# A change to a kernel

A Trainium2 kernel in raw Bass. Each change is traced through the code before it is run; then its result is given, and at the end why.

## The inputs

From the reference program:

~~~python
D_MODEL = 2048
BATCH = 1
SEQ = 256
DEPTH = 1
POOL_WIDTH = D_MODEL // 2
POOL_WINDOWS = (2, 4, 8, 16)
N_POOL_GROUPS = len(POOL_WINDOWS)
POOL_GROUP = POOL_WIDTH // N_POOL_GROUPS
N_Q_HEADS = 16
N_KV_HEADS = 4
GROUP = N_Q_HEADS // N_KV_HEADS
HEAD_DIM = D_MODEL // N_Q_HEADS
NSA_WIDTH = N_Q_HEADS * HEAD_DIM
KV_WIDTH = N_KV_HEADS * HEAD_DIM
CMP_BLOCK = 32
CMP_STRIDE = 16
CMP_HIDDEN = 2 * HEAD_DIM
SEL_BLOCK = 64
N_SEL = 16
WINDOW = 512
Q_BLOCK = 128
ROPE_THETA = 10000.0
EPS = 1e-6
NEG = -1e30
FORCE = 1e6
N_BRANCHES = 2
IN_SPLITS = (POOL_WIDTH, POOL_WIDTH, NSA_WIDTH, KV_WIDTH, KV_WIDTH, KV_WIDTH, KV_WIDTH,
             KV_WIDTH, KV_WIDTH, NSA_WIDTH, 3 * N_Q_HEADS)
D_IN = sum(IN_SPLITS)
FOX_HEADS = 8
FOX_HEAD_DIM = 128
FOX_WIDTH = FOX_HEADS * FOX_HEAD_DIM
ATTN_BLOCK = 128
MLSTM_HEADS = 4
MLSTM_QK_DIM = 128
MLSTM_V_DIM = 256
MLSTM_QK_WIDTH = MLSTM_HEADS * MLSTM_QK_DIM
MLSTM_V_WIDTH = MLSTM_HEADS * MLSTM_V_DIM
MLSTM_CONV = 4
def setup_inputs(seed=0):
    out = dict(first_inputs(seed))
    for name, value in second_inputs(seed + 1).items():
        if name != "x":
            out[name + "_2"] = value
    return out
def setup_inputs(seed=0):
    import zlib
    import numpy as np
    out = dict(_drawn_inputs(seed))
    spreads = {}
    factors = {'cmp_pe_k': 8.0,
     'cmp_pe_v': 3.001,
     'b_merge': 22.689,
     'mlstm_conv_b_2': 6.068,
     'mlstm_i_bias_2': 64.0,
     'fox_out_norm_w_2': 9.419,
     'mlstm_out_norm_w_2': 9.397,
     'norm2_w_2': 9.888,
     'final_norm_w_2': 7.703}
    for name, (base, spread) in spreads.items():
        noise = np.random.default_rng([zlib.crc32(name.encode()), seed]).standard_normal(out[name].shape)
        drawn = base * np.exp(spread * noise) if base else spread * noise
        out[name] = __import__('jax').numpy.asarray(drawn.astype(out[name].dtype))
    for name, factor in factors.items():
        out[name] = (out[name] * factor).astype(out[name].dtype)
    return out
~~~

## The kernel

This version passes the check below. Parts that the changes do not touch are left out, as marked.

~~~python
from contextlib import ExitStack
import numpy as np
import concourse.bass as bass
from concourse import mybir
ALU = mybir.AluOpType
ACT = mybir.ActivationFunctionType
AX = mybir.AxisListType
F32 = mybir.dt.float32
F32R = mybir.dt.float32r
U32 = mybir.dt.uint32
P = 128
T = 256
TB = T // P
D = 2048
KC = D // P
# ... lines 16 to 18 left out
RING = 4
SLOT = 2048
# ... lines 21 to 23 left out
HQ, HKV, DH = 16, 4, 128
# ... lines 25 to 28 left out
FH = 8
MH, MV = 4, 256
PH, NK, TOPK = 8, 128, 16
# ... lines 32 to 56 left out
FIRST_PARAMS = 128 + KC
NARROW = {"narrow1": 48, "narrow2": ROW_AT[2] + MH}
# ... lines 59 to 65 stand in the diff
          ("pek", CB), ("pev", CB), ("convw", 32), ("convb", 8), ("fbias", 1), ("ibias", 1), ("mfbias", 1),
          ("keysT", 2 * NK), ("cone", 1), ("fnwk", KC), ("tokens", 8)]
# ... lines 68 to 87 left out
def fills_per_bank(name, n):
    if name in ("in_t", "gn", "nsa_out", "in2_t", "wq", "peer_u"):
        return (n,) * 4
    if name in ("in_u", "merge"):
# ... lines 92 to 99 stand in the diff
def earlier_fills():
    at, out = [1] * 4, {}
    for name, n in PHASES:
        out[name] = tuple(at)
        at = [a + f for a, f in zip(at, fills_per_bank(name, n))]
    return out
def build_two_blocks(nc, x, stream, cmpw, params, stage1, mixw_in, fnw1, fnw, gates_dram, acts_dram, out):
# ... lines 107 to 109 left out
    B0 = earlier_fills()
    S0 = split_pairs()
    with ExitStack() as ctx:
# ... lines 113 to 116 left out
        bank = [ctx.enter_context(nc.psum_tensor(f"bank{b}", [P, 512], F32)) for b in range(8)]
        raw = [sb(f"raw{s}", [P, SLOT]) for s in range(2)]
        whi = [sb(f"whi{s}", [P, SLOT], F32R) for s in range(2)]
        wlo = [sb(f"wlo{s}", [P, SLOT], F32R) for s in range(2)]
        xres = sb("xres", [P, TB, D])
        hT2 = sb("hT2", [P, KC, 2, T], F32R)
        hTh, hTl = hT2[:, :, 0, :], hT2[:, :, 1, :]
# ... lines 124 to 139 left out
        def column(weight, k):
            return prm(weight, k, k + 1) if isinstance(weight, str) else weight[:, k:k + 1]
        ident = prm("ident")
# ... lines 143 to 186 left out
        conv = region(12288, 2048).rearrange("p (j t) -> p j t", t=T)
# ... lines 188 to 190 left out
        knat = region(21504, 512).rearrange("p (h d) -> p h d", h=MH)
        av = [region(22016, 264), region(24712, 264)]
        CN = region(22280, 4 * 264).rearrange("p (h e) -> p h e", h=MH)
        Dm = region(23336, 256).rearrange("p (a s) -> p a s", a=2)
        Sm = region(23592, 256).rearrange("p (a s) -> p a s", a=2)
        SmT = region(23848, 256).rearrange("p (a s) -> p a s", a=2)
# ... lines 197 to 239 left out
        mst = st[:, 144:160].rearrange("p (a c) -> p a c", a=2)
# ... lines 241 to 246 left out
        raw_free = [sem(f"raw_free{s}") for s in range(2)]
        hi_ready = [sem(f"hi_ready{s}") for s in range(2)]
        slot_used = [sem(f"slot_used{s}") for s in range(2)]
        hTh_part, hTl_part = sem("hTh_part"), sem("hTl_part")
# ... lines 251 to 256 left out
        bank_free = [sem(f"bank_free{b}") for b in range(4)]
# ... lines 258 to 279 left out
        merged_ready, x1_ready, x2_ready, fnw1_in = (sem(n) for n in (
# ... lines 281 to 288 left out
        (f_scores, f_read, f_max, f_exp, f_T, f_copied, f_o, f_oread) = (sem(n) for n in (
            "f_scores", "f_read", "f_max", "f_exp", "f_T", "f_copied", "f_o", "f_oread"))
        (m_scores, m_max, m_exp, m_sm, m_T, m_copied, m_num, m_read) = (sem(n) for n in (
            "m_scores", "m_max", "m_exp", "m_sm", "m_T", "m_copied", "m_num", "m_read"))
# ... lines 293 to 300 left out
        dve_step, act_step, pool_step = sem("dve_step"), sem("act_step"), sem("pool_step")
        def stepper(eng, s):
            n = [0]
            def step(ins):
                n[0] += 1
                ins.then_inc(s, 1)
                eng.wait_ge(s, n[0])
# ... lines 308 to 310 left out
        def consumed(name, i, s):
            return i * 2 + (G0[name][0] + s // 2 + 1)
        def rounded(name, i, s):
# ... lines 314 to 321 stand in the diff
            return i * 2 + (s // 2 + 1)
        def bc(ap, shape):
            return ap.to_broadcast(shape)
        block = ctx.enter_context(nc.Block())
        @block.sync
        def _(sp):
            for b in range(TB):
                sp.dma_start(xres[:, b, :], x[0, b * P:(b + 1) * P, :]).then_inc(x_block[b], 16)
            sp.dma_start(par[:, 0:FIRST_PARAMS], params[:, 0:FIRST_PARAMS]).then_inc(few_params, 16)
            for s in range(2):
                sp.dma_start(raw[s][:], stream[s]).then_inc(slot_full[s], 16)
            sp.dma_start(par[:, FIRST_PARAMS:], params[:, FIRST_PARAMS:]).then_inc(params_in, 16)
            sp.dma_start(region(stage1_at, n_stage1), stage1).then_inc(stage1_in, 16)
            with sp.Fori(1, PAIRS) as g:
                for s in range(2):
                    sp.wait_ge(raw_free[s], g)
                    sp.dma_start(raw[s][:], stream[g * 2 + s]).then_inc(slot_full[s], 16)
            sp.wait_ge(raw_free[0], PAIRS)
            sp.dma_start(raw[0][:], fnw.partition_broadcast(P)).then_inc(fnw_in, 16)
# ... lines 341 to 347 left out
        def _(pe):
            mm = nc.tensor.matmul
            def turn_piece(n, f):
                if n % 2:
                    pe.wait_ge(x1_ready if n == 1 else x2_ready, TB * (f // 2 + 1))
                elif f % 4 == 0:
                    pe.wait_ge(xn_ready, 2 * n + f // 2 + 2)
                if f >= turn_again(n, f):
                    pe.wait_ge(hTl_part, 8 * n + f - turn_again(n, f) + 1)
# ... lines 357 to 363 stand in the diff
                    turn_piece(n, f)
            def parts_of(n):
                return lambda k: pe.wait_ge(hTl_part, 8 * n + k // 2 + 1)
            def t_slot(name, i, s, between=None, order=range(KC), ready=None):
                b, t = s // 2, s % 2
                if t == 0:
                    pe.wait_ge(bank_free[b], i + B0[name][b])
                pe.wait_ge(raw_free[t], consumed(name, i, s))
                for at, k in enumerate(order):
                    if ready is not None:
                        ready(at)
                    ks = slice(k * P, (k + 1) * P)
                    for n, (w, x_) in enumerate(((whi, hTh), (whi, hTl), (wlo, hTh))):
                        last = mm(bank[b][:, t * T:(t + 1) * T], w[t][:, ks], x_[:, k, :],
                                  start=(at == 0 and n == 0), stop=(at == KC - 1 and n == 2))
                    if at == KC - 1:
                        last.then_inc(slot_used[t], 1)
                    if between is not None:
                        between(k)
# ... lines 383 to 414 left out
            def row_slot(to, s, t, low_parts, beside=False):
                for n, (x_, w) in enumerate(((hTh, whi), (hTl, whi), (hTh, wlo))):
                    if n == 2:
                        low_parts()
                    for kk in range(4):
                        k = 4 * s + kk
                        if beside and n == 0 and kk == 2:
                            pe.wait_ge(branch_split, 8 + 2)
                        src = (ghi, glo, ghi)[n] if beside and kk < 2 else x_
                        for b in range(TB):
# ... lines 425 to 441 stand in the diff
                        pe.wait_ge(bank_free[2 * h + b], i + B0[name][2 * h + b])
                    for s in range(RING):
                        t = s % 2
                        if before is not None:
                            before(i, h, s)
                        pe.wait_ge(hi_ready[t], i * 4 + rounded(name, h, s))
                        row_slot(bank[2 * h:2 * h + 2], s, t, lambda: pe.wait_ge(raw_free[t], i * 4 + consumed(name, h, s)),
                                 name == "out1" and (i, h, s) == (0, 0, 0))
# ... lines 450 to 457 left out
            def narrow(name, dst):
                n = NARROW[name]
                for t in range(2):
                    pe.wait_ge(raw_free[t], consumed(name, 0, t))
# ... lines 462 to 563 left out
            units = HQ * TB
# ... lines 565 to 619 left out
            def last_features(n):
                def ready(k):
# ... lines 622 to 648 left out
            def fox_scores(u):
                h, qb = divmod(u, TB)
                a, nk = u % 2, (qb + 1) * P
                if u >= 2:
                    pe.wait_ge(f_read, u - 1)
                mm(bank[4 + a][:, 0:nk], pT[:, FQ0 + h, qb * P:(qb + 1) * P], pT[:, FK0 + h, 0:nk],
                   start=True, stop=False)
                mm(bank[4 + a][:, 0:nk], bc(ident[:, h:h + 1], [P, P]), rows[:, 7, 0:nk],
                   start=False, stop=True).then_inc(f_scores, 1)
            def fox_turn(u):
                qb, a = u % TB, u % 2
                pe.wait_ge(f_exp, u + 1)
                if u >= 2:
                    pe.wait_ge(f_copied, u - 1)
                for k in range(qb + 1):
                    last = nc.tensor.transpose(bank[6 + a][:, k * P:(k + 1) * P], SP2[:, a, k * P:(k + 1) * P], ident)
                last.then_inc(f_T, 1)
            def fox_values(u):
                h, qb = divmod(u, TB)
                a = u % 2
                pe.wait_ge(f_copied, u + 1)
                if u >= 2:
                    pe.wait_ge(f_oread, u - 1)
                for k in range(qb + 1):
                    last = mm(bank[2 + a][:, 0:DH], PT2[:, a, k * P:(k + 1) * P],
                              vN2[:, h // 4, k, (h % 4) * DH:(h % 4 + 1) * DH], start=(k == 0), stop=(k == qb))
                last.then_inc(f_o, 1)
            units = FH * TB
            pe.wait_ge(nat_copied, 1)
            pe.wait_ge(q_ready, 1)
            for b in range(2, 4):
                pe.wait_ge(bank_free[b], B0["in2_m"][b])
            fox_scores(0)
# ... lines 682 to 699 stand in the diff
                if u >= 2:
                    pe.wait_ge(m_sm, u - 1)
                cs = slice(c * P, (c + 1) * P)
                mm(bank[4 + a][:, 0:P], conv[:, h, cs], conv[:, 4 + h, cs], start=True, stop=True)
                mm(bank[4 + a][:, P:2 * P], bc(ident[:, h:h + 1], [P, P]), rows[:, 9, cs],
                   start=True, stop=True).then_inc(m_scores, 1)
            def m_turn(u):
                a = u % 2
                pe.wait_ge(m_sm, u + 1)
                if u >= 2:
                    pe.wait_ge(m_copied, u - 1)
                if u >= MH + 2:
                    pe.wait_ge(m_read, u - 1)
                nc.tensor.transpose(bank[6 + a][:, 0:P], Sm[:, a, :], ident).then_inc(m_T, 1)
            def m_values(u):
                c, h = divmod(u, MH)
                a = u % 2
                pe.wait_ge(m_copied, u + 1)
                if u >= 2:
                    pe.wait_ge(m_read, u - 1)
                if c == 1:
                    mm(bank[2 + a][:, MV:2 * MV], conv[:, h, P:2 * P], CN[:, h, 0:MV], start=True, stop=True)
                    mm(bank[6 + a][:, P:P + 1], conv[:, h, P:2 * P], CN[:, h, MV:MV + 1], start=True, stop=True)
                else:
                    pe.wait_ge(C_copied, h + 1)
                mm(bank[2 + a][:, 0:MV], SmT[:, a, :], vN2[:, 2 + h // 2, c, (h % 2) * MV:(h % 2 + 1) * MV],
                   start=True, stop=True).then_inc(m_num, 1)
            def m_state(h):
                pe.wait_ge(av_ready, h + 1)
                if h >= 2:
# ... lines 730 to 768 stand in the diff
                    pe.wait_ge(scale_ready, 2)
                pe.wait_ge(bank_free[hp % 4], B0["wq"][hp % 4] + hp // 4 + 1)
                if hp >= 4:
                    pe.wait_ge(qs_copied, hp - 3)
                for b in range(TB):
                    last = mm(bank[4 + hp % 4][:, b * NK:(b + 1) * NK], qT3[:, hp, b * P:(b + 1) * P],
# ... lines 775 to 823 left out
        def _(act):
            step = stepper(act, act_step)
            A = nc.scalar.activation
            def split(name, i, s):
                t = s % 2
                act.wait_ge(slot_full[t], loaded(name, i, s))
                act.wait_ge(slot_used[t], rounded(name, i, s))
                w = 8 * NARROW[name] if name in NARROW else SLOT
                A(whi[t][:, 0:w], raw[t][:, 0:w], ACT.Copy).then_inc(hi_ready[t], 1)
            def phase(name, after, lo=0, hi=None, started=False, ahead=None):
# ... lines 834 to 841 left out
                for s in range(RING):
                    if s + 1 < RING:
                        split(name, lo + n - 1, s + 1)
                    elif ahead is not None:
                        split(ahead, lo + n if ahead == name else 0, 0)
                    after(n - 1, s)
            def high_parts(n, weight, pieces=range(8)):
# ... lines 849 to 855 stand in the diff
                A(out, in_, ACT.Sqrt).then_inc(rt_done, 1)
            def keep(i, s):
                pass
            def phase_n(name, dst, between=None, started=False, ahead=None, scale=1.0):
                def evac(g):
                    act.wait_ge(slot_used[1], multiplied(name, g, 3))
                    A(dst[:, g, 0, :], bank[2 * (g % 2)][:], ACT.Copy, scale=scale).then_inc(bank_free[2 * (g % 2)], 1)
# ... lines 863 to 994 left out
            units = HQ * TB
# ... lines 996 to 1089 left out
            for n in range(1, 4 * RING):
# ... lines 1091 to 1094 left out
                if n == 2:
# ... lines 1096 to 1098 left out
                    A(token_scale[:], bank[4][:, 0:T], ACT.Copy).then_inc(scale_ready, 1)
# ... lines 1100 to 1109 left out
            act.wait_ge(rstd2_ready, 1)
            phase_n("in2_v", vN2, gate_rows, started=True, ahead="in2_m", scale=rstd2[:, 0:1])
# ... lines 1112 to 1119 stand in the diff
                    if name == "in2_n" and s == 3:
                        act.wait_ge(slot_used[1], multiplied(name, i, 3))
                        if i < 2:
                            A(vN2[:, 2 + i, 0, :], bank[0][:], ACT.Copy, scale=rstd2[:, 0:1]).then_inc(bank_free[0], 1)
                        else:
                            for b in range(TB):
                                A(vN2[:, 2 + i, b, :], bank[b][:], ACT.Tanh,
                                  scale=half_rstd2[:, b:b + 1]).then_inc(bank_free[b], 1)
# ... lines 1128 to 1131 left out
            A(natc[:, 0:36], bank[4][:, 0:36], ACT.Copy).then_inc(nat_copied, 1)
            def fox_square(u):
                h, qb = divmod(u, TB)
                act.wait_ge(f_oread, u + 1)
# ... lines 1136 to 1144 left out
            def fox_copy(u):
# ... lines 1146 to 1149 left out
                A(PT2[:, a, 0:n], bank[6 + a][:, 0:n], ACT.Copy).then_inc(f_copied, 1)
            units = FH * TB
            fox_exp(0)
            mix_split(MIX_FIRST)
            for u in range(units):
                mix_evac(u + MIX_FIRST - 1)
                mix_split(u + MIX_FIRST + 1)
                fox_copy(u)
                if u + 1 < units:
                    fox_exp(u + 1)
                if u == CONV_UNIT + 8:
                    act.wait_ge(conv_done, 8)
# ... lines 1162 to 1169 stand in the diff
                A(Dm[:, a, :], Dm[:, a, :], ACT.Exp, bias=mst[:, a, 1:2])
                A(mst[:, a, 3:5], mst[:, a, 1:3], ACT.Exp).then_inc(m_exp, 1)
            def m_copy(u):
                a = u % 2
                act.wait_ge(m_T, u + 1)
                if u >= 2:
                    act.wait_ge(m_num, u - 1)
                A(SmT[:, a, :], bank[6 + a][:, 0:P], ACT.Copy).then_inc(m_copied, 1)
            def cell_square(c, h):
                at = MH * c + h
                act.wait_ge(cells, CELL_AT[c][h])
# ... lines 1181 to 1188 stand in the diff
                mix_evac(n - 1)
                mix_split(n + 1)
                if u >= units - 2:
                    m_copy(u)
                if u + 1 < units:
                    m_exps(u + 1)
                if u < units - 2:
# ... lines 1196 to 1201 left out
                    cell_square(0, 0)
                    cell_square(0, 1)
# ... lines 1204 to 1226 stand in the diff
                else:
                    split("wq", 0, n - 4 * RING)
# ... lines 1229 to 1236 stand in the diff
            root(2, rt, msq)
            rows_of = scores.rearrange("p (b u) n -> p b u n", b=TB)
# ... lines 1239 to 1354 left out
        def _(pool):
# ... lines 1356 to 1368 left out
            for c in range(2 * NG):
# ... lines 1370 to 1380 left out
                nc.gpsimd.tensor_tensor(u, bufs[1 - a][:, PAD:], u, ALU.subtract).then_inc(pooled, 1)
                pool.wait_ge(pooled, c + 1)
            pool.wait_ge(zero_rows, 1)
            for j in range(NK):
                if j >= 2:
                    pool.wait_ge(zeroed[j % 2], 16 * (j // 2))
# ... lines 1387 to 1392 stand in the diff
                    for b in range(TB):
                        nc.gpsimd.indirect_dma_start(
# ... lines 1395 to 1398 left out
            for c in range(4):
                cs = slice(c * 512, (c + 1) * 512)
                pool.wait_ge(x3_ready, c + 1)
                nc.gpsimd.tensor_tensor(weighted[:, 0, cs], xres[:, 0, cs], raw[0][:, cs], ALU.mult).then_inc(x3_weighted[0], 1)
        @block.vector
        def _(dve):
# ... lines 1405 to 1410 left out
            def scaled(n, src, scale):
                for h in range(2):
                    for b in range(TB):
                        at = slice(h * 1024, (h + 1) * 1024)
                        V.tensor_scalar(scr_of[n][:, b * D:(b + 1) * D][:, at], src(b)[:, at], scale[:, b:b + 1], None,
                                        ALU.mult).then_inc(xn_ready, 1)
            def low_parts(n, weight, pieces=range(8)):
# ... lines 1418 to 1424 stand in the diff
            def split(name, i, s):
                t = s % 2
                dve.wait_ge(hi_ready[t], rounded(name, i, s))
                w = 8 * NARROW[name] if name in NARROW else SLOT
                V.tensor_tensor(wlo[t][:, 0:w], raw[t][:, 0:w], whi[t][:, 0:w].bitcast(F32),
                                ALU.subtract).then_inc(raw_free[t], 1)
# ... lines 1431 to 1473 left out
            def evac_n(name, dst, between=None, ahead=None, scale=None):
                def evac(g):
                    dve.wait_ge(slot_used[1], multiplied(name, g, 3))
                    if scale is None:
                        last = V.tensor_copy(dst[:, g, 1, :], bank[2 * (g % 2) + 1][:])
                    else:
                        last = V.tensor_scalar(dst[:, g, 1, :], bank[2 * (g % 2) + 1][:], scale, None, ALU.mult)
                    last.then_inc(bank_free[2 * (g % 2) + 1], 1)
                phase_n(name, evac, between, True, ahead)
            def weigh_x1(g):
                gs = slice(g * 512, (g + 1) * 512)
                for b in range(TB):
# ... lines 1486 to 1497 stand in the diff
            for b in range(TB):
                dve.wait_ge(x_block[b], 16)
            scaled(0, lambda b: xres[:, b, :], rstd)
            dve.wait_ge(few_params, 16)
            low_parts(0, "norm1")
# ... lines 1503 to 1608 left out
            units = HQ * TB
# ... lines 1610 to 1696 left out
            def last_branches(_, s):
# ... lines 1698 to 1701 left out
                if s == 3:
                    dve.wait_ge(branch_high, 9)
                    V.tensor_tensor(glo[:], gate0[:, 0:2, :], ghi[:].bitcast(F32), ALU.subtract).then_inc(branch_split, 1)
# ... lines 1705 to 1708 left out
            split("out1", 0, 1)
            sum_branch(3, 3)
            weigh_branch(3, 1)
            for n, j in enumerate((4, 5, 6, 7, 0)):
# ... lines 1713 to 1719 stand in the diff
                step(V.tensor_scalar(sums2[:, 0:2], sums2[:, 0:2], 1.0 / D, EPS, ALU.mult, ALU.add))
# ... lines 1721 to 1797 left out
            def gate_rows(g, s):
# ... lines 1799 to 1835 left out
                elif (g, s) == (2, 2):
                    V.tensor_copy(rows[0:4, 10, 0:P], rows[0:4, 8, 0:P])
                    V.tensor_scalar(rows[0:4, 10, P:T], rows[0:4, 8, P:T], rowst[0:4, 2:3], None, ALU.add)
                    V.tensor_tensor(rowst[0:4, 1:2], bl, rowst[0:4, 2:3], ALU.subtract).then_inc(a_ready, 1)
            evac_n("in2_v", vN2, gate_rows, "in2_m", rstd2[:, 1:2])
# ... lines 1841 to 1848 stand in the diff
                    if name == "in2_m" and s % 2 == 1:
                        b = s // 2
                        dve.wait_ge(slot_used[1], multiplied(name, i, s))
# ... lines 1852 to 1854 left out
                    if name == "in2_n" and s == 3 and i < 2:
                        dve.wait_ge(slot_used[1], multiplied(name, i, 3))
# ... lines 1857 to 1859 left out
            for b in range(4):
                dve.wait_ge(bank_free[b], B0["in2_v"][b])
            V.tensor_scalar(pT[:, FQ0:FQ0 + 8, :], pT[:, FQ0:FQ0 + 8, :], SCALE, None, ALU.mult).then_inc(q_ready, 1)
# ... lines 1863 to 1876 left out
            def fox_out(u):
                h, qb = divmod(u, TB)
                a = u % 2
                dve.wait_ge(f_exp, u + 1)
                step(V.reciprocal(rz[:, a, 0:1], sums[:, a, 0:1]))
                dve.wait_ge(f_o, u + 1)
                V.tensor_scalar(scr2[:, qb, h * DH:(h + 1) * DH], bank[2 + a][:, 0:DH], rz[:, a, 0:1], None,
                                ALU.mult).then_inc(f_oread, 1)
            units = FH * TB
            fox_mask(0)
            mix_split(MIX_FIRST)
            for u in range(units):
# ... lines 1889 to 1894 left out
                if 0 <= u - CONV_UNIT < 8:
                    if u == CONV_UNIT:
                        dve.wait_ge(bank_free[0], B0["in2_m"][0] + 1)
                        dve.wait_ge(bank_free[1], B0["in2_m"][1] + 1)
                    elif u == CONV_UNIT + 4:
                        dve.wait_ge(bank_free[0], B0["in2_n"][0])
                        dve.wait_ge(bank_free[1], B0["in2_n"][1])
                    convolve(u - CONV_UNIT)
# ... lines 1903 to 1909 stand in the diff
                dve.wait_ge(m_scores, u + 1)
# ... lines 1911 to 1917 left out
                V.tensor_tensor(mst[:, a, 2:3], g_col, mst[:, a, 0:1], ALU.subtract).then_inc(m_max, 1)
            def m_weigh(u):
                a = u % 2
                dve.wait_ge(m_exp, u + 1)
                if u >= 2:
                    dve.wait_ge(m_T, u - 1)
                V.tensor_tensor_reduce(Sm[:, a, :], bank[4 + a][:, 0:P], Dm[:, a, :], 1.0, 0.0, ALU.mult, ALU.add,
                                       mst[:, a, 5:6]).then_inc(m_sm, 1)
            def m_out(u):
                c, h = divmod(u, MH)
                a = u % 2
                dve.wait_ge(m_num, u + 1)
                dve.wait_ge(m_sm, u + 1)
                if c == 1:
                    step(V.tensor_scalar(numt[:, a, :], bank[2 + a][:, MV:2 * MV], mst[:, a, 4:5], None, ALU.mult))
                    V.scalar_tensor_tensor(out=mst[:, a, 5:6], in0=bank[6 + a][:, P:P + 1], scalar=mst[:, a, 4:5],
                                           in1=mst[:, a, 5:6], op0=ALU.mult, op1=ALU.add)
                    step(V.tensor_tensor(numt[:, a, :], bank[2 + a][:, 0:MV], numt[:, a, :], ALU.add))
                else:
                    step(V.tensor_copy(numt[:, a, :], bank[2 + a][:, 0:MV]))
                step(V.tensor_scalar(mst[:, a, 6:7], mst[:, a, 5:6], -1.0, None, ALU.mult))
                step(V.tensor_tensor(mst[:, a, 6:7], mst[:, a, 6:7], mst[:, a, 5:6], ALU.max))
                step(V.tensor_tensor(mst[:, a, 6:7], mst[:, a, 6:7], mst[:, a, 3:4], ALU.max))
                step(V.reciprocal(mst[:, a, 7:8], mst[:, a, 6:7]))
                V.tensor_scalar(scr2[:, c, 1024 + h * MV:1024 + (h + 1) * MV], numt[:, a, :], mst[:, a, 7:8], 0.5,
                                ALU.mult, ALU.mult).then_inc(m_read, 1)
            def tanh_made(g):
                for b in range(TB):
                    dve.wait_ge(bank_free[b], B0["in2_n"][b] + 3 + g)
            def gate_cells(c, h, n):
                dve.wait_ge(m_read, MH * c + h + n)
# ... lines 1949 to 1951 left out
            def m_scaled(h):
                a_col = natc[:, 32 + h:33 + h]
                V.tensor_scalar(av[h % 2][:, 0:MV], vN2[:, 2 + h // 2, 0, (h % 2) * MV:(h % 2 + 1) * MV], a_col, None, ALU.mult)
                V.tensor_copy(av[h % 2][:, MV:MV + 1], a_col).then_inc(av_ready, 1)
            def m_state(h):
                dve.wait_ge(C_ready, h + 1)
                V.tensor_copy(CN[:, h, 0:MV + 1], bank[2 + h % 2][:, 0:MV + 1]).then_inc(C_copied, 1)
            units = MH * TB
            for b in range(2):
                dve.wait_ge(bank_free[b], B0["in2_n"][b] + 2)
# ... lines 1962 to 1967 stand in the diff
                if u + 1 < units:
                    m_mask(u + 1)
                    m_weigh(u + 1)
                if u + 1 < MH:
                    m_scaled(u + 1)
                if u < MH:
                    m_state(u)
                mix_split(n + 1)
# ... lines 1976 to 1983 stand in the diff
                m_out(u)
# ... lines 1985 to 1987 left out
                if u in (2, 3):
                    fa = scr2[:, u - 2, 0:1024].rearrange("p (h e) -> p h e", h=FH)
                    V.tensor_tensor(fa, fa, bc(hrt[:, u - 2, 0:8].unsqueeze(2), [P, FH, DH]), ALU.mult).then_inc(xn_ready, 1)
                if u == 3:
                    tanh_made(0)
# ... lines 1993 to 1998 stand in the diff
                    gate_cells(1, 3, 1)
            dve.wait_ge(head_sq, FH * TB + units)
            V.tensor_scalar(hss[:, :, 8:12], hss[:, :, 8:12], 1.0 / MV, EPS, ALU.mult, ALU.add).then_inc(head_ms, 1)
            dve.wait_ge(head_rt, 2)
            step(V.reciprocal(hrt[:, :, 8:12], hrt[:, :, 8:12]))
# ... lines 2004 to 2022 stand in the diff
                elif n == 4 * RING:
                    split("wq", 0, 0)
                    low_parts(3, "norm3", range(4, 6))
                    add_out2(3)
# ... lines 2027 to 2035 left out
            dve.sem_inc(rstd3_ready, 1)
# ... lines 2037 to 2052 left out
            def key_rows(hp):
                dve.wait_ge(qs_copied, hp + 1)
                rows_ = [(scores[:, 2 * PH * b + hp, :], topv[:, b, hp, :], topi[:, b, hp, :]) for b in range(TB)]
# ... lines 2056 to 2104 left out
            def scale_acts():
                pair = act_in.rearrange("p (j t) -> p j t", t=T)
# ... lines 2107 to 2185 left out
def cols_t(w):
    k, n = w.shape
    return w.reshape(k // P, P, n // P, P).transpose(2, 1, 0, 3).reshape(n // P, P, k)
def cols_n(w):
    n = w.shape[1]
    return w.reshape(4, 4, P, n // 512, 512).transpose(3, 0, 2, 1, 4).reshape(n // 512 * 4, P, SLOT)
def on_partitions(v):
    return v.reshape(-1, P).T
def layout(i):
# ... lines 2195 to 2215 left out
    stream = np.concatenate([
        *(cols_t(w) for w in (kcr, vcr, ks, kw, q)), cols_n(vs), cols_n(vw), halves(gb3),
        *(cols_t(w) for w in (gn, u, gp)), cols_t(i["w_merge"][0]).reshape(8, 4, P, D)[list(MERGE_ORDER)].reshape(32, P, D), pool_out,
# ... lines 2219 to 2225 stand in the diff
    def rot(pos):
        ang = (pos.astype(f)[None, :] * inv[:, None]).astype(f)
# ... lines 2228 to 2279 left out
~~~

## The check

Each version is built for the chip and then run in the instruction-level simulator with its race detector on. The run must end, and the outputs must be finite and agree with the reference within bounds. A version can fail by a data race, a semaphore race, a deadlock, NaN or inf, wrong values, a read of memory that it has not written, or a refusal by the build. The simulator fills memory that was never written with NaN and refuses most reads of bytes that still belong to an earlier tile.

## Change 1, to the kernel above

~~~diff
--- before.py
+++ after.py
@@ -59,7 +59,12 @@
 MIX = [("in2_m", i, s) for i in range(2) for s in range(RING)] + [("in2_n", g, s) for g in range(4) for s in range(RING)]
 MIX_FIRST = 2
 CELL_AT = ((1, 1, 4, 4), (2, 3, 5, 6))
-CONV_UNIT = 5
+CONV_UNIT = 4
+OUT2 = [(0, 0), (0, 1), (1, 0), (1, 1), (0, 2), (0, 3), (1, 2), (1, 3), *((g, s) for g in (2, 3) for s in range(RING))]
+OUT2_BANKS = ((0, 1), (4, 5), (2, 3), (0, 1))
+CELL_BANKS = (6, 7, 2, 3)
+ADDED_AT = {OUT2.index((g, 3)) + 1: g for g in range(3)}
+SQUARED_AT = {n + 2 + b: (b, g) for n, g in ADDED_AT.items() for b in range(TB)}
 PARAMS = [("ident", 128), ("norm1", KC), ("mask", 256), ("cos", 256), ("sin", 256), ("ccos", NC4), ("csin", NC4),
           ("cmask", TB * NCMP), ("cvalid", TB * NCMP), ("iota", 128),
           ("norm2", KC), ("norm3", KC), ("mixnorm", KC), ("pscale", 8), ("bmerge", 32),
@@ -92,8 +97,10 @@
         return (2 * n, 2 * n, 0, 0)
     if name in ("in2_m", "in2_n"):
         return (n, n, 0, 0)
-    if name in ("in_n", "out1", "in2_v", "out2"):
+    if name in ("in_n", "out1", "in2_v"):
         return (n // 2,) * 4
+    if name == "out2":
+        return tuple(sum(b in pair for pair in OUT2_BANKS) for b in range(4))
     if name == "pool_out":
         return (n,) * 4
     return (0,) * 4
@@ -314,8 +321,11 @@
             return i * 2 + (S0[name] + s // 2 + 1)
         def multiplied(name, i, s):
             return i * 2 + (S0[name] + s // 2 + 2)
-        def turn_bank(n, f):
-            return bank[f % 2] if n == 2 and f < 4 else bank[4 + f % 4]
+        def turn_at(n, k):
+            f = k // 2
+            if n == 2 and f < 4:
+                return bank[4 + k % 4][:, T:2 * T]
+            return bank[CELL_BANKS[f - 4] if n == 2 else 4 + f % 4][:, k % 2 * T:k % 2 * T + T]
         def turn_again(n, f):
             return 2 if n == 2 and f < 4 else 8 if n == 2 else 4
         def acts(i, s):
@@ -357,7 +367,7 @@
                 for c in range(4):
                     k, b = 2 * f + c // 2, c % 2
                     rows_ = xres[:, b, k * P:(k + 1) * P] if n % 2 else scr_of[n][:, b * D + k * P:b * D + (k + 1) * P]
-                    last = nc.tensor.transpose(turn_bank(n, f)[:, c * P:(c + 1) * P], rows_, ident)
+                    last = nc.tensor.transpose(turn_at(n, k)[:, b * P:(b + 1) * P], rows_, ident)
                 last.then_inc(turned, 1)
             def turn_norm(n):
                 for f in range(8):
@@ -425,17 +435,34 @@
                             last = mm(to[b][:], src[:, k, b * P:(b + 1) * P], w[t][:, kk * 512:(kk + 1) * 512],
                                       start=(k == 0 and n == 0), stop=(k == KC - 1 and n == 2))
                 last.then_inc(slot_used[t], 1)
-            def pair_slot(name, g, s):
+            def pair_slot(name, g, s, beside=None):
                 if s == 0:
                     for b in range(TB):
                         pe.wait_ge(bank_free[b], g + B0[name][b])
                 t = s % 2
                 pe.wait_ge(hi_ready[t], rounded(name, g, s))
-                row_slot(bank[0:2], s, t, lambda: pe.wait_ge(raw_free[t], consumed(name, g, s)))
-            def mix_slot(n):
-                if n < len(MIX):
-                    name, i, s = MIX[n]
-                    (t_slot if name == "in2_m" else pair_slot)(name, i, s)
+                def low_parts():
+                    pe.wait_ge(raw_free[t], consumed(name, g, s))
+                    if beside is not None:
+                        beside()
+                row_slot(bank[0:2], s, t, low_parts)
+            def mix_slot(n, beside=None):
+                if n >= len(MIX):
+                    out2_slot(n - len(MIX))
+                elif MIX[n][0] == "in2_m":
+                    t_slot(*MIX[n])
+                else:
+                    pair_slot(*MIX[n], beside)
+            def out2_slot(m):
+                g, s = OUT2[m]
+                t = m % 2
+                if s == 0 and g != 1:
+                    for b in OUT2_BANKS[g]:
+                        pe.wait_ge(bank_free[b], B0["out2"][b] + g // 3)
+                if g == 0:
+                    pe.wait_ge(hTl_part, 16 + 2 * (s + 1))
+                pe.wait_ge(hi_ready[t], rounded("out2", 0, m))
+                row_slot([bank[b] for b in OUT2_BANKS[g]], s, t, lambda: pe.wait_ge(raw_free[t], consumed("out2", 0, m)))
             def n_slots(name, i, before=None):
                 for h in range(2):
                     for b in range(TB):
@@ -682,18 +709,6 @@
             fox_scores(1)
             for n in range(1, MIX_FIRST):
                 mix_slot(n)
-            for u in range(units):
-                fox_turn(u)
-                if u + 2 < units:
-                    fox_scores(u + 2)
-                mix_slot(u + MIX_FIRST)
-                fox_values(u)
-            pe.wait_ge(f_copied, units)
-            pe.wait_ge(f_oread, units)
-            pe.wait_ge(q_ready, 2)
-            for h in range(MH):
-                last = nc.tensor.transpose(bank[7][:, h * P:(h + 1) * P], conv[:, 4 + h, 0:P], ident)
-            last.then_inc(knat_ready, 1)
             def m_sc(u):
                 c, h = divmod(u, MH)
                 a = u % 2
@@ -730,39 +745,50 @@
                     pe.wait_ge(m_read, h - 1)
                 mm(bank[2 + h % 2][:, 0:MV + 1], knat[:, h, :], av[h % 2][:, 0:MV + 1], start=True,
                    stop=True).then_inc(C_ready, 1)
+            for u in range(units):
+                fox_turn(u)
+                if u + 2 < units:
+                    fox_scores(u + 2)
+                else:
+                    pe.wait_ge(q_ready, 2)
+                    pe.wait_ge(f_read, u + 1)
+                    m_sc(u + 2 - units)
+                mix_slot(u + MIX_FIRST)
+                fox_values(u)
+            pe.wait_ge(f_copied, units)
+            for h in range(MH):
+                last = nc.tensor.transpose(bank[7][:, h * P:(h + 1) * P], conv[:, 4 + h, 0:P], ident)
+            last.then_inc(knat_ready, 1)
+            def first_state():
+                pe.wait_ge(f_oread, FH * TB)
+                pe.wait_ge(knat_copied, 1)
+                m_state(0)
             units = MH * TB
-            m_sc(0)
-            m_sc(1)
-            pe.wait_ge(knat_copied, 1)
             for u in range(units):
+                if u == 1:
+                    pe.wait_ge(knat_copied, 1)
                 m_turn(u)
                 if u + 2 < units:
                     m_sc(u + 2)
-                if u < MH:
+                if 0 < u < MH:
                     m_state(u)
-                n = MIX_FIRST + FH * TB + u
-                mix_slot(n)
-                if n == len(MIX):
-                    for b in range(2):
-                        pe.wait_ge(bank_free[b], B0["out2"][b])
-                if n >= len(MIX):
+                mix_slot(MIX_FIRST + FH * TB + u, first_state if u == 0 else None)
+                if u in (4, 5):
                     for f in range(2):
-                        turn_piece(2, 2 * (n - len(MIX)) + f)
+                        turn_piece(2, 2 * (u - 4) + f)
                 m_values(u)
-            def mixed(i, h, s):
-                if (h, s) == (0, 0):
-                    pe.wait_ge(hTl_part, 16 + 4)
-                if (h, s) == (0, 1):
-                    for f in range(4, 8):
-                        turn_piece(2, f)
-                if h == 0 and s >= 2:
-                    pe.wait_ge(hTl_part, 16 + 2 * (s + 1))
-            n_slots("out2", 0, mixed)
-            def out2_ready(i, h, s):
-                if h == 1 and s > 0:
+            for m in range(2, 4):
+                out2_slot(m)
+            for f in range(4, 8):
+                turn_piece(2, f)
+            for m in range(4, 4 * RING):
+                g, s = OUT2[m]
+                if g == 3 and s > 0:
+                    if s == 1:
+                        pe.wait_ge(x2_ready, 2 * TB)
                     turn_piece(3, 2 * s - 2)
                     turn_piece(3, 2 * s - 1)
-            n_slots("out2", 1, out2_ready)
+                out2_slot(m)
             keysT = prm("keysT").rearrange("p (s n) -> p s n", s=2)
             def key_scores(hp):
                 if hp == 3:
@@ -849,7 +875,7 @@
                 for f in pieces:
                     act.wait_ge(turned, 8 * n + f + 1)
                     for k in range(2 * f, 2 * f + 2):
-                        last = A(hTh[:, k, :], turn_bank(n, f)[:, k % 2 * T:k % 2 * T + T], ACT.Copy, scale=column(weight, k))
+                        last = A(hTh[:, k, :], turn_at(n, k), ACT.Copy, scale=column(weight, k))
                     last.then_inc(hTh_part, 1)
             def root(n, out, in_):
                 act.wait_ge(ms_ready, n + 1)
@@ -1112,8 +1138,8 @@
             def mix_split(n):
                 if n < len(MIX):
                     split(*MIX[n])
-                elif n == len(MIX):
-                    split("out2", 0, 0)
+                else:
+                    split("out2", *divmod(n - len(MIX), RING))
             def mix_evac(n):
                 if n < len(MIX):
                     name, i, s = MIX[n]
@@ -1162,8 +1188,6 @@
                     A(conv, conv, ACT.Silu).then_inc(conv_silu, 1)
                 if u >= 2:
                     fox_square(u - 2)
-            act.wait_ge(knat_ready, 1)
-            A(knat, bank[7][:].rearrange("p (h d) -> p h d", h=MH), ACT.Copy).then_inc(knat_copied, 1)
             def m_exps(u):
                 a = u % 2
                 act.wait_ge(m_max, u + 1)
@@ -1181,8 +1205,10 @@
                 A(region(at * MV, MV), scr2[:, c, 1024 + h * MV:1024 + (h + 1) * MV], ACT.Square,
                   accum_out=hss[:, c, 8 + h:9 + h]).then_inc(head_sq, 1)
             units = MH * TB
+            m_exps(0)
             fox_square(FH * TB - 2)
-            m_exps(0)
+            act.wait_ge(knat_ready, 1)
+            A(knat, bank[7][:].rearrange("p (h d) -> p h d", h=MH), ACT.Copy).then_inc(knat_copied, 1)
             fox_square(FH * TB - 1)
             for u in range(units):
                 n = MIX_FIRST + FH * TB + u
@@ -1204,23 +1230,21 @@
                 if u == 6:
                     cell_square(1, 0)
                     cell_square(1, 1)
-                if u >= 6:
-                    high_parts(2, "mixnorm", range(2 * (u - 6), 2 * (u - 6) + 2))
+                if u in (4, 5):
+                    high_parts(2, "mixnorm", range(2 * (u - 4), 2 * (u - 4) + 2))
+            split("out2", 0, 3)
             A(one[:, 1:2], one[:, 0:1], ACT.Sqrt)
             for c, h in ((0, 2), (0, 3), (1, 2), (1, 3)):
                 cell_square(c, h)
             act.wait_ge(head_ms, 2)
             A(hrt[:, :, 8:12], hss[:, :, 8:12], ACT.Sqrt).then_inc(head_rt, 1)
-            split("out2", 0, 1)
+            split("out2", 1, 0)
             high_parts(2, "mixnorm", range(4, 8))
             def square_x2(b, g):
                 act.wait_ge(x2_ready, TB * g + b + 1)
                 A(squared[:, 4 * b + g, :], xres[:, b, g * 512:(g + 1) * 512], ACT.Square,
                   accum_out=half_sq[:, 0, b, g:g + 1]).then_inc(sq_done, 1)
-            def squares3(g, s):
-                if g > 0 and s > 1:
-                    square_x2(s - 2, g - 1)
-            for n in range(2, 4 * RING + 2):
+            for n in range(RING + 1, 4 * RING + 2):
                 g, s = divmod(n, RING)
                 if n < 4 * RING:
                     split("out2", g, s)
@@ -1229,8 +1253,8 @@
                 if 3 * RING + 2 <= n <= 4 * RING:
                     f = 2 * (n - 3 * RING - 2)
                     high_parts(3, "norm3", range(f, f + 2))
-                if n < 4 * RING:
-                    squares3(g, s)
+                if n in SQUARED_AT:
+                    square_x2(*SQUARED_AT[n])
             high_parts(3, "norm3", range(6, 8))
             for b in range(TB):
                 square_x2(b, 3)
@@ -1387,6 +1411,8 @@
                 pool.dma_start(gates_rows[j], token_scale[:]).then_inc(zeroed[j % 2], 16)
             for q in range(2):
                 pool.wait_ge(zeroed[q], 16 * (NK // 2))
+            pool.wait_ge(hi_ready[1], rounded("out2", 0, 3))
+            nc.gpsimd.tensor_tensor(wlo[1][:], raw[1][:], whi[1][:].bitcast(F32), ALU.subtract).then_inc(raw_free[1], 1)
             for h in range(PH):
                 pool.wait_ge(head_chosen, h + 1)
                 for k in range(TOPK):
@@ -1418,7 +1444,7 @@
                 for f in pieces:
                     dve.wait_ge(hTh_part, 8 * n + f + 1)
                     for k in range(2 * f, 2 * f + 2):
-                        last = V.scalar_tensor_tensor(out=hTl[:, k, :], in0=turn_bank(n, f)[:, k % 2 * T:k % 2 * T + T],
+                        last = V.scalar_tensor_tensor(out=hTl[:, k, :], in0=turn_at(n, k),
                                                       scalar=column(weight, k), in1=hTh[:, k, :].bitcast(F32),
                                                       op0=ALU.mult, op1=ALU.subtract)
                     last.then_inc(hTl_part, 1)
@@ -1486,12 +1512,13 @@
                     dve.wait_ge(x1_ready, TB * g + b + 1)
                     V.tensor_tensor(scr_of[1][:, b * D:(b + 1) * D][:, gs], xres[:, b, gs], fnw1_sb[:, gs],
                                     ALU.mult).then_inc(x1_weighted, 1)
-            def residual(g, ready, scale):
+            def residual(g, ready, scale, banks):
                 gs = slice(g * 512, (g + 1) * 512)
                 for b in range(TB):
-                    step(V.scalar_tensor_tensor(out=xres[:, b, gs], in0=bank[2 * (g % 2) + b][:], scalar=scale, in1=xres[:, b, gs],
+                    step(V.scalar_tensor_tensor(out=xres[:, b, gs], in0=bank[banks[b]][:], scalar=scale, in1=xres[:, b, gs],
                                                 op0=ALU.mult, op1=ALU.add))
-                    dve.sem_inc(bank_free[2 * (g % 2) + b], 1)
+                    if banks[b] < 4:
+                        dve.sem_inc(bank_free[banks[b]], 1)
                     dve.sem_inc(ready, 1)
             dve.wait_ge(sq_done, 2)
             mean_square(0)
@@ -1713,7 +1740,7 @@
                 branch_low_part(12 + n, j, gate0)
             def add_out1(g):
                 dve.wait_ge(slot_used[1], multiplied("out1", g, 3))
-                residual(g, x1_ready, 0.5)
+                residual(g, x1_ready, 0.5, (2 * (g % 2), 2 * (g % 2) + 1))
             def scale_of_tokens():
                 dve.wait_ge(sq_done, 2 + 16)
                 step(V.tensor_reduce(sums2, half_sq.rearrange("p v b g -> p (v b) g"), AX.X, ALU.add))
@@ -1841,8 +1868,8 @@
             def mix_split(n):
                 if n < len(MIX):
                     split(*MIX[n])
-                elif n == len(MIX):
-                    split("out2", 0, 0)
+                else:
+                    split("out2", *divmod(n - len(MIX), RING))
             def mix_evac(n):
                 if n < len(MIX):
                     name, i, s = MIX[n]
@@ -1903,7 +1930,6 @@
                 if u == CONV_UNIT + 9:
                     dve.wait_ge(conv_silu, 1)
                     V.tensor_scalar(conv[:, 4:8, :], conv[:, 4:8, :], SCALE, None, ALU.mult).then_inc(q_ready, 1)
-            fox_out(units - 1)
             def m_mask(u):
                 c, h = divmod(u, MH)
                 a = u % 2
@@ -1962,6 +1988,7 @@
             m_mask(0)
             m_weigh(0)
             m_scaled(0)
+            fox_out(FH * TB - 1)
             for u in range(units):
                 n = MIX_FIRST + FH * TB + u
                 mix_evac(n - 1)
@@ -1976,8 +2003,6 @@
                 if u == 0:
                     dve.wait_ge(head_sq, FH * TB)
                     V.tensor_scalar(hss[:, :, 0:8], hss[:, :, 0:8], 1.0 / DH, EPS, ALU.mult, ALU.add).then_inc(head_ms, 1)
-                if u >= 6:
-                    low_parts(2, "mixnorm", range(2 * (u - 6), 2 * (u - 6) + 2))
                 if u == 7:
                     gate_cells(0, 2, 2)
                     gate_cells(1, 2, 1)
@@ -1993,6 +2018,7 @@
                     gate_cells(0, 0, 2)
                 if u in (4, 5):
                     gate_cells(1, u - 4, 1)
+                    low_parts(2, "mixnorm", range(2 * (u - 4), 2 * (u - 4) + 2))
                 if u == 6:
                     tanh_made(1)
                 if u == 7:
@@ -2004,19 +2030,18 @@
             for b in range(TB):
                 ce = scr2[:, b, 1024:2048].rearrange("p (h e) -> p h e", h=MH)
                 V.tensor_tensor(ce, ce, bc(hrt[:, b, 8:12].unsqueeze(2), [P, MH, MV]), ALU.mult).then_inc(xn_ready, 1)
-            split("out2", 0, 1)
             low_parts(2, "mixnorm", range(4, 8))
             def add_out2(g):
-                dve.wait_ge(slot_used[1], multiplied("out2", g, 3))
+                dve.wait_ge(slot_used[1], multiplied("out2", 0, OUT2.index((g, 3))))
                 if g == 0:
                     dve.wait_ge(x2_back, 1)
-                residual(g, x2_ready, 1.0)
-            for n in range(2, 4 * RING + 2):
+                residual(g, x2_ready, 1.0, OUT2_BANKS[g])
+            for n in range(RING, 4 * RING + 2):
                 g, s = divmod(n, RING)
                 if n < 4 * RING:
                     split("out2", g, s)
-                    if s == 0:
-                        add_out2(g - 1)
+                    if n in ADDED_AT:
+                        add_out2(ADDED_AT[n])
                     if n >= 3 * RING + 2:
                         f = 2 * (n - 3 * RING - 2)
                         low_parts(3, "norm3", range(f, f + 2))
@@ -2219,7 +2244,7 @@
         cols_t(i["w_nsa_out"][0]), cols_n(i["w_out"][0]),
         *(cols_t(w) for w in (fq, fk)), halves(row_w), cols_n(fv), cols_t(mq), cols_t(mk),
         *(cols_n(w) for w in (mv, mo)),
-        cols_n(i["w_out_2"][0]), cols_t(i["peer_w_q_2"][0]),
+        cols_n(i["w_out_2"][0])[[g * RING + s for g, s in OUT2]], cols_t(i["peer_w_q_2"][0]),
         peer_u, peer_v])
     t = np.arange(T)
     inv = (f(10000.0) ** (-np.arange(64, dtype=f) / f(64))).astype(f)
~~~

### Trace

1. Hunks in diff order.
 - Constants: `CONV_UNIT` 5→4; new `OUT2`, `OUT2_BANKS`, `CELL_BANKS`, `ADDED_AT`, `SQUARED_AT`.
 - `fills_per_bank`: out2 counted from `OUT2_BANKS`.
 - `turn_at` replaces `turn_bank`: pieces f<4 of n=2 go to upper halves of banks 4-7, f 4-7 to banks 6, 7, 2, 3.
 - PE: `pair_slot` gets `beside`, `mix_slot` runs on into new `out2_slot`; m_sc(0), m_sc(1) move into the last fox units; m_state(0) moves inside a slot; out2 loop rewritten.
 - ACT: `high_parts`, `mix_split`, knat copy after m_exps(0), mixnorm pieces at u 4, 5, out2 splits, squares.
 - Pool: computes the low part of out2 slot 3 into `wlo[1]`, increments `raw_free[1]`.
 - DVE: `residual` takes banks, fox_out(15) later, low_parts at u 4, 5, out2 splits from n=RING.
 - Host: out2 stream permuted.

2. Tables. `OUT2` indices: (0,3) is 5, (1,3) is 7, (2,3) is 11. `ADDED_AT` = {6:0, 8:1, 12:2}. `SQUARED_AT`: 8:(0,0), 9:(1,0), 10:(0,1), 11:(1,1), 14:(0,2), 15:(1,2). The ACT loop covers n 5..17, so all six run, then g=3 twice: eight squares. The host index g*RING+s matches the `cols_n` order, so stream slot m holds (g,s) of `OUT2[m]`.

3. Fill counts. Old out2: n=2 would give one... `n_slots("out2", 0)` and 1 used h 0,1, thus groups 0..3 over pairs (0,1),(2,3): two per bank. New: banks 0,1 twice, 2,3 once, as `OUT2_BANKS` = (0,1),(4,5),(2,3),(0,1) gives. Later phases read `B0["wq"]`, taken from the same table. `residual` increments bank_free only for banks below 4: 2,2,1,1. Counts agree. g=3 waits B0+1 on banks 0,1, met by g=0's residual.

4. Slot order. MIX has 8+16=24 slots; MIX_FIRST 2, fox 16, so cell u uses n=18+u: u=6 is n=24, out2 m=0; u=7 is m=1. Then m=2,3, pieces 4-7, m 4..15. `t = m % 2` continues parity. `rounded("out2",0,m)` uses m//2, equal to the pair number whichever way g,s divide, since the neighbouring helpers show s//2 with i*2 for the lead; ACT's split("out2",g,s) uses g*2+s//2 = m//2. Equal.

5. Splits. `mix_split(n+1)` in cell units reaches n+1=26 at u=7, so m=2. Old code only split m=0 there. Thus on ACT m=0 at u=5, m=1 at u=6, m=2 at u=7; then `split("out2",0,3)`, `split("out2",1,0)`, then loop from n=5. On DVE m=0,1,2 in cell units, m=3 on Pool, loop from n=4. All sixteen covered on both. DVE's m=2 waits hi_ready[0], increments raw_free[0]; m=3 raw_free[1] is Pool's. Then raw_free[1] is incremented by DVE for m=1, Pool for m=3, DVE for m=5.

6. Is the mixed-engine count on raw_free[1] ordered? DVE m=5 waits `hi_ready[1]` for m=5; ACT's m=5 split waits slot_full for a load which waits `raw_free[1]` g, i.e. m=3's increment. So Pool's increment precedes DVE's. Pool's waits hi_ready for m=3, which follows DVE's m=1. Ordered. wlo[1] write by Pool: ACT m=3 waited slot_used for m=1, so PE is done with wlo[1]; DVE's m=1 write was seen by PE. Pool operands are SBUF, legal. `wlo` F32R output matches DVE's form.

7. Can Pool reach this line in time? Before it come gate-row zeroing and `zeroed` waits; the head_chosen loop follows. Zeroing needs `zero_rows` and token_scale, in left-out lines; the loop polls DMA only, and `gates_rows[j]` stores do not depend on out2 by what prints. `pool.wait_ge(hi_ready[1], ...)` sits before the head loop, which needs wq, later. No cycle appears.

8. Turn pieces at u=4,5: `turn_piece(2, 0..3)` on PE, before m_values(u). turn_at(2,k): bank 4+k%4, columns 256..511; k=0..7 uses each of banks 4-7 twice. m_scores occupies 0..255 of banks 4,5; m_turn uses 0..127 of 6,7 and P:P+1 in c=1. Bytes are disjoint, yet banks are shared, so bank conflicts are a question. At u=4 PE transposes into banks 4,5,6,7 while DVE works. Which readers can be active? DVE: m_mask(5) and m_weigh(5) read bank 5; ACT: m_copy(4) reads bank 6, high_parts read the turned banks; DVE m_out(3) earlier read bank 3 and bank 6/7 column P.

9. Ordering of those accesses. PE order at u=4: m_turn(4) (bank 6, after m_sm 5), m_sc(6) (bank 4), mix_slot(22), turn pieces 0,1 (banks 4,5,6,7), m_values(4). m_sc(6) already was issued into bank 4 after m_sm u-1. DVE m_mask(5) waits m_scores 6 and reads bank 5, m_weigh(5) reads bank 5, no PE wait on m_sm 6 before turn piece 0 writes bank 5 at columns 256..511 unless f>=... `turn_piece` waits `xn_ready`, 2*2+f//2+2 = 6 at f=0. xn_ready is raised by DVE: `u in (2,3)` fox multiplies. At DVE u=3 the multiply precedes m_mask(5), which is run at DVE u=4 (u+1=5). So xn_ready 6 does not cover it.

10. Old code placed these pieces in `bank[f % 2]`, with a bank_free wait. Now the test is whether PE at u=4 pieces can overlap DVE's m_mask(5)/m_weigh(5) on bank 5, or m_mask(6) on bank 4. DVE at u=4: mix_evac(21), m_mask(5), m_weigh(5), mix_split(23), m_out(4). PE reaches pieces at u=4 after mix_slot(22), i.e. MIX[22] = in2_n group 3 s=2. That needs raw_free[0] for slot 22, which is DVE's mix_split(22), at DVE u=3, before m_mask(5). So mix_slot(22) does not close it. m_turn(4) needs m_sm 5, DVE u=3.

11. Further at PE u=4, m_sc(6) waits m_sm u-1 = 5 with u=6: same. So nothing PE waits on before the pieces of u=4 requires DVE's m_weigh(5) finished. m_exps(5) on ACT sits between m_mask(5) and m_weigh(5), making that window long. Meanwhile PE mix_slot(22) runs 24 matmuls of 512 columns, near 5 µs, so PE may land the piece while m_weigh(5) reads bank 5 in all partitions: k=1 writes bank 5, columns 256..511.

12. Does the Trainium skill count that as a fault? The PSUM page says engines on one bank and quadrant collide at disjoint columns too. Tile-level byte disjointness does not help. The question is whether the check's race detector counts it; option B names a PSUM bank conflict. Against that, the passing kernel: m_sc(u+2) writes bank 4+a only after m_sm; fox likewise waits f_read. In c=1, `mm(bank[6 + a][:, P:P + 1]` at m_values(u) writes bank 6+a after m_copied u+1; and m_turn waits `m_read, u - 1` for u>=MH+2, precisely because DVE reads column P of that bank, though bytes 0:P are disjoint from P:P+1. That wait guards a bank, not bytes. The kernel therefore treats same-bank access as needing order.

13. Similar places: piece 1 at u=4 uses k=2,3, banks 6 and 7, with ACT's m_copy(4) reading bank 6 after m_T 5. PE's piece comes before m_values(4), the place holding the m_copied 5 wait. ACT and DVE also read upper halves of banks 4..7 by high_parts while PE runs m_sc(7) at u=5 into bank 5: that waits m_sm 6, not hTl_part. ACT at u=4 runs high_parts near the unit's end, low_parts follow on DVE after m_out(4), while PE's m_turn(5) and m_sc(7) write banks 7 and 5. At DVE u=4 m_sm 6 comes before low_parts(0,1), so m_sc(7) into bank 5 may run while DVE reads bank 5 columns 256..511.

14. m_sc(7) still has to clear m_turn(5), which needs m_sm 6 and m_copied 4, m_read 4 at u=5 (u>=6 only). Nothing there waits on hTl_part. Pieces for u=5 wait `hTl_part` 8*2+f-2+1 because `turn_again` is 2, so that wait closes the piece reuse only, one step too late for m_sc(7) and m_turn(5).

15. Weighing. Counts, stream order, raw_free and bank_free close. The riskiest access is the mixnorm pieces in banks 4-7 beside the live cell scores: disjoint bytes, shared banks, and no printed wait between PE's piece at u=4 and DVE's read in m_weigh(5), ACT's m_copy(4), or between low_parts and m_sc(7). The forecast is a PSUM bank conflict, if the detector reports unordered same-bank accesses; should it only compare bytes, the version likely runs through.

Verdict before the run: it fails with a data race (chance of passing: 36 in 100).

### Result

The version failed with a data race.

~~~text
PsumBankConflict: PSUM bank conflict (core 0): PE WRITE(bank5) and the earlier DVE READ(bank5) both use PSUM bank 5, partitions 0-31, and nothing orders them: the earlier instruction is DVE instruction #1100 and engine PE is only synchronized with DVE instructions through #1098.
Prior Instruction I-14263 : DVE TensorScalarPtr wait:S[m_scores]>=6 out=[dt.float32@R_set+23464:[[25088, 128], [1, 128]]] in=[dt.float32@bank5_set+128:[[512, 128], [1, 128]], dt.float32@R_set+24669:[[25088, 128], [1, 1]], dt.float32@par_set+272:[[1696, 128], [1, 128]]] op0=AluOpType.add reverse0=False op1=AluOpType.add reverse1=False apply_transpose=False is_tensor_scalar_addr=False is_scalar_tensor_tensor=True is_tensor_tensor_scan=False negate_second_output=False  update:S[dve_step]++1
Current Instruction I-6616 :  PE Matmult out=[dt.float32@bank5_set+256:[[512, 128], [1, 128]]] in=[dt.float32@par_set:[[1696, 128], [1, 128]], dt.float32@R_set+17536:[[25088, 128], [1, 128]]] start_tensor_calc=True stop_tensor_calc=True is_transpose=True tile_size=(128, 128) tile_position=(0, 0) 
~~~

## Trying a fix

Steps 9 to 11 found it: the PE write at `bank5`+256 is `turn_piece(2, 0)` with k=1 at u=4; the DVE read with `m_scores`>=6 is `m_mask(5)`, instruction #1100, beyond #1098. Steps 13 and 14 name the neighbouring gaps; waits must close both sides of the pieces.

~~~diff
--- before.py
+++ after.py
@@ -768,4 +768,6 @@
                 if u == 1:
                     pe.wait_ge(knat_copied, 1)
+                if u in (5, 6):
+                    pe.wait_ge(hTl_part, 16 + 2 * (u - 4))
                 m_turn(u)
                 if u + 2 < units:
@@ -775,4 +777,6 @@
                 mix_slot(MIX_FIRST + FH * TB + u, first_state if u == 0 else None)
                 if u in (4, 5):
+                    pe.wait_ge(m_sm, u + 2)
+                    pe.wait_ge(m_copied, u + 1)
                     for f in range(2):
                         turn_piece(2, 2 * (u - 4) + f)
@@ -1232,4 +1236,5 @@
                     cell_square(1, 1)
                 if u in (4, 5):
+                    act.wait_ge(m_read, u + 1)
                     high_parts(2, "mixnorm", range(2 * (u - 4), 2 * (u - 4) + 2))
             split("out2", 0, 3)
~~~

`m_sm` and `m_copied` end the reads of banks 4 to 7 before the pieces. ACT's `m_read` wait puts its piece reads after `m_values(u)` and `m_out(u)`; `hTl_part` 18 and 20 hold back the next cell writes. Each awaited increment comes from unit u, or from the unit before for `hTl_part`, and is reached without anything that the waiting engine issues after its wait, so no cycle appears in printed lines. The main risk is a later fault that the early stop hid, in the out2 slots or the Pool split. Chance of passing: 77 in 100.

The patched version passed the check.

The pass confirms the three edits together; no run tested one alone, and the patched version was not run on a chip. They cure the fault. Given up is overlap: PE starts `m_turn(5)` and `m_turn(6)` only after `low_parts` has read the pieces of the unit before. `m_out(4)`'s read of bank 6, column `P`, is ended by the `hTl_part` wait too.

## Why change 1 failed

The rule that decides is per bank and 32-partition quadrant, in the message and in the Trainium skill's PSUM page; disjoint columns do not help. Before the change these pieces used `bank[f % 2]` after a `bank_free` wait, away from the banks of the cell scores.

The fault could also show on a chip: by the same page, a TensorE write and a VectorE read overlapping in one bank and quadrant raise `PSUM_COLLISION`, with wrong data.

The trace in hindsight. Steps 9 to 11 decided it: they found the missing wait.

Step 8 is false in "m_out(3) earlier read bank 3 and bank 6/7 column P": u = 3 gives c = 0, so it reads bank 3 only. It also gives the column `P:P+1` to m_turn, but `m_values` writes it. Step 13 lets DVE read by high_parts; DVE reads by `low_parts`.

The result settles step 12's doubt: the checker counts banks. That step's "option B" refers to nothing in this text. The hazards of steps 13 and 14 were not reported, since the run stopped at the first conflict; the patched version orders them too, with `m_copied` before the pieces and `hTl_part` before the next cell writes. Its `m_read` wait closes a hazard that the trace did not name: `m_values(4)` writes column `P` of bank 6 and `m_out(4)` reads it, and nothing kept ACT's `high_parts` from reading bank 6 meanwhile; unit 5 does the same in bank 7. Step 7 rested on left-out lines.

To carry over. When a change moves transposes into unused columns of PSUM banks that another stage still uses, list every engine's accesses to each bank and quadrant in that loop trip and the trips next to it, the reads that empty the transposes included, and for each two on different engines find a wait, or a chain of waits, that orders them. Disjoint columns order nothing.
